# A change to a kernel

A Trainium2 kernel in Tile. Each change is traced through the code before it is run; then its result is given, and at the end why.

## The inputs

From the reference program:

~~~python
D_MODEL = 1024
BATCH = 1
SEQ = 1024
DEPTH = 1
HEAD_DIM = 64
D_ATTN = D_MODEL // 2
D_RWKV = D_MODEL - D_ATTN
D_MIX = D_ATTN + D_RWKV
N_ATTN_HEADS = D_ATTN // HEAD_DIM
N_RWKV_HEADS = D_RWKV // HEAD_DIM
DILATED_BRANCHES = ((128, 1), (512, 4), (2048, 16))
Q_BLOCK = 128
LORA_DECAY = 32
LORA_AAA = 32
LORA_MV = 32
LORA_GATE = 96
D_FF = 4 * D_MODEL
NORM_EPS = 1e-6
GN_EPS = 64e-5
N_SHIFT = 3 * D_RWKV + LORA_DECAY + LORA_AAA + LORA_GATE
N_COLS_FIRST = 3 * D_ATTN + N_SHIFT
N_COLS_REST = N_COLS_FIRST + LORA_MV
kernel_name = "hybrid_dilated_attn_rwkv7_sandwich"
_drawn_inputs = setup_inputs
def setup_inputs(seed: int = 0) -> dict:
    key = jax.random.key(seed)
    ks = iter(jax.random.split(key, 40))
    f32 = jnp.float32
    nrm = lambda shape, scale: jax.random.normal(next(ks), shape, f32) * scale
    gain = lambda shape: 1.0 + nrm(shape, 0.05)
    L1 = DEPTH - 1
    return {
        "x": nrm((BATCH, SEQ, D_MODEL), 1.0),
        "norm_mix_pre": gain((DEPTH, D_MODEL)),
        "norm_mix_post": gain((DEPTH, D_MODEL)),
        "norm_ffn_pre": gain((DEPTH, D_MODEL)),
        "norm_ffn_post": gain((DEPTH, D_MODEL)),
        "w_in_first": nrm((D_MODEL, N_COLS_FIRST), D_MODEL ** -0.5),
        "w_in_rest": nrm((L1, D_MODEL, N_COLS_REST), D_MODEL ** -0.5),
        "mu_shift": jax.random.uniform(next(ks), (DEPTH, N_SHIFT), f32),
        "mu_shift_mv": jax.random.uniform(next(ks), (L1, LORA_MV), f32),
        "attn_out_gain": gain((DEPTH, D_ATTN)),
        "decay_w0": jax.random.uniform(next(ks), (DEPTH, D_RWKV), f32, -5.0, 0.0),
        "decay_up": nrm((DEPTH, LORA_DECAY, D_RWKV), 0.5 * LORA_DECAY ** -0.5),
        "aaa_a0": nrm((DEPTH, D_RWKV), 0.1),
        "aaa_up": nrm((DEPTH, LORA_AAA, D_RWKV), 0.5 * LORA_AAA ** -0.5),
        "mv_v0": nrm((L1, D_RWKV), 0.5),
        "mv_up": nrm((L1, LORA_MV, D_RWKV), 0.5 * LORA_MV ** -0.5),
        "gate_up": nrm((DEPTH, LORA_GATE, D_RWKV), LORA_GATE ** -0.5),
        "k_k": 0.85 + nrm((DEPTH, D_RWKV), 0.1),
        "k_a": 1.0 + nrm((DEPTH, D_RWKV), 0.1),
        "r_k": nrm((DEPTH, N_RWKV_HEADS, HEAD_DIM), 0.1),
        "gn_w": gain((DEPTH, D_RWKV)),
        "gn_b": nrm((DEPTH, D_RWKV), 0.02),
        "w_out": nrm((DEPTH, D_MIX, D_MODEL), D_MIX ** -0.5),
        "w_ffn_up": nrm((DEPTH, D_MODEL, D_FF), D_MODEL ** -0.5),
        "w_ffn_down": nrm((DEPTH, D_FF, D_MODEL), D_FF ** -0.5),
    }
def setup_inputs(seed=0):
    import zlib
    import numpy as np
    out = dict(_drawn_inputs(seed))
    spreads = {}
    factors = {'decay_up': 5.252, 'aaa_a0': 3.836, 'gn_w': 3.302, 'gn_b': 8.0}
    for name, (base, spread) in spreads.items():
        noise = np.random.default_rng([zlib.crc32(name.encode()), seed]).standard_normal(out[name].shape)
        drawn = base * np.exp(spread * noise) if base else spread * noise
        out[name] = __import__('jax').numpy.asarray(drawn.astype(out[name].dtype))
    for name, factor in factors.items():
        out[name] = (out[name] * factor).astype(out[name].dtype)
    return out
~~~

## The kernel

This version passes the check below. Parts that the changes do not touch are left out, as marked.

~~~python
import math
import numpy as np
import concourse.bass as bass
import concourse.tile as tile
from concourse import mybir
F32 = mybir.dt.float32
F32R = mybir.dt.float32r
I32 = mybir.dt.int32
AF = mybir.ActivationFunctionType
OP = mybir.AluOpType
AX = mybir.AxisListType
PSUM = bass.MemoryType.PSUM
DRAM = bass.MemoryType.DRAM
P = 128
S = 1024
D = 1024
KB = D // P
NH = 8
DH = 64
CH = 64
DFF = 4 * D
NORM_EPS = 1e-6
GN_EPS = 64e-5
MAGIC = 0x5F3759DF
DECAY = 0.5 * math.exp(-0.5)
NEG = 1e30
XG = (0, 1, 0, 1, 1, 0, 1, 0)
PRI = (300, 600, 3500, 2500)
PC_GPRE, PC_GFFN, PC_GATT, PC_MU, PC_MUL = 0, 8, 16, 20, 32
PC_W0, PC_A0, PC_KK, PC_KA, PC_RK, PC_N = 34, 38, 42, 46, 50, 54
CC_ID, CC_BONE, CC_MASK, CC_MK32, CC_N = 0, 128, 130, 322, 386
def hybrid_kernel(tc, x, par, cst, strip, win, wup_lora, gup, gnwb, grow, wout, wup, wdown, out, dbg=None):
    nc = tc.nc
    PE, V, A, G = nc.tensor, nc.vector, nc.scalar, nc.gpsimd
    dbg = dbg or {}
    def mm(o, lhsT, rhs, start=True, stop=True):
        return PE.matmul(o, lhsT, rhs, start=start, stop=stop, skip_group_check=True)
    def mm3(o, lh, ll, rh, rl, start, stop):
        mm(o, lh, rh, start, False)
        mm(o, ll, rh, False, False)
        mm(o, lh, rl, False, stop)
    with (
        tc.tile_pool(name="const", bufs=1) as cp,
        tc.tile_pool(name="stage", bufs=2) as stg,
        tc.tile_pool(name="small", bufs=2) as sm,
        tc.tile_pool(name="psum", bufs=2, space=PSUM) as ps,
        tc.tile_pool(name="dram", bufs=1, space=DRAM) as dp,
    ):
        c = cp.tile([P, CC_N], F32, name="cst")
        pr = cp.tile([P, PC_N], F32, name="par")
# ... lines 51 to 53 left out
        def rsqrt(y, xin, n, nm, tg=""):
            p = xin.shape[0]
            ti = sm.tile([P, 16], I32, name=f"rsi_{nm}", tag="rsi" + tg)[:p, :n]
            m = sm.tile([P, 16], F32, name=f"rsm_{nm}", tag="rsm" + tg)[:p, :n]
            V.tensor_scalar(ti, xin.bitcast(I32), 1, None, op0=OP.logical_shift_right)
            V.tensor_scalar(y.bitcast(I32), ti, -1, MAGIC, op0=OP.mult, op1=OP.add)
            for _ in range(3):
                V.tensor_tensor(m, y, y, OP.mult)
                V.scalar_tensor_tensor(m, m, -0.5, xin, OP.mult, OP.mult)
                V.scalar_tensor_tensor(y, m, 1.5, y, OP.add, OP.mult)
        eps = cp.tile([P, 1], F32, name="eps")
        V.memset(eps, NORM_EPS)
        eps1 = cp.tile([P, 1], F32, name="eps1")
        A.activation(eps1, eps, AF.Sqrt)
        def rstd1(y, ssum, nm):
            sq_, v_, m = (sm.tile([P, 1], F32, name=f"r1{c_}_{nm}", tag="r1" + c_, bufs=4) for c_ in "svm")
            A.activation(sq_, ssum, AF.Sqrt, scale=1.0 / D, bias=eps)
            V.tensor_scalar(v_, ssum, -0.5 / D, -0.5 * NORM_EPS, op0=OP.mult, op1=OP.add)
            V.reciprocal(y, sq_)
            V.tensor_tensor(m, y, y, OP.mult)
            V.tensor_tensor(m, m, v_, OP.mult)
            V.scalar_tensor_tensor(y, m, 1.5, y, OP.add, OP.mult)
        r_d = dp.tile([S, 512], F32, name="r_d")
        a_d = dp.tile([S, 512], F32, name="a_d")
        g_d = dp.tile([S, 512], F32, name="g_d")
        x_d = dp.tile([S, D], F32, name="x_d")
        t_d = dp.tile([2, 512, S], F32, name="t_d")
        zs_d = dp.tile([24, P, S], F32, name="zs_d")
        n_d = [dp.tile([16, 4160], F32, name=f"n_d{i}") for i in range(3)]
        z_d = [dp.tile([16, 4160], F32, name=f"z_d{i}") for i in range(3)]
        u_d = [dp.tile([P, 16 * 512], F32, name=f"u_d{i}") for i in range(7)]
        t2_d = dp.tile([P, 16 * 512], F32, name="t2_d")
        left = tc.tile_pool(name="hT", bufs=1)
        hpool = left.__enter__()
        hT = hpool.tile([P, 2, KB, S], F32R, name="hT", tag="big")
        ev_ctx = tc.tile_pool(name="ev", bufs=2)
        evp = ev_ctx.__enter__()
        def gcopy(dst, src):
            G.tensor_scalar(dst, src, 1.0, 0.0, op0=OP.mult, op1=OP.add)
        def load_w(src, nm):
            raw = stg.tile([P, KB, P], F32, name=f"wr_{nm}", tag="wr")
            nc.sync.dma_start(raw, src)
            hi = stg.tile([P, KB, P], F32R, name=f"wh_{nm}", tag="wh")
            lo = stg.tile([P, KB, P], F32R, name=f"wl_{nm}", tag="wl")
            A.activation(hi, raw, AF.Copy)
            return raw, hi, lo
        wslab = lambda i: win[i].rearrange("p (k m) -> p k m", k=KB)
        def proj_mm(nm, hf, hi, lo):
            pz = ps.tile([P, 512], F32, name=f"z_{nm}_{hf}", tag="z")
            ts = slice(hf * 512, hf * 512 + 512)
            for k in range(KB):
                mm3(pz, hi[:, k, :], lo[:, k, :], hT[:, 0, k, ts], hT[:, 1, k, ts], k == 0, k == KB - 1)
            return pz
        def proj(nm, blk, evac):
            raw, hi, lo = load_w(wslab(blk), nm)
            G.tensor_tensor(lo, raw, hi.bitcast(F32), OP.subtract)
            for hf in range(2):
                evac(hf, proj_mm(nm, hf, hi, lo))
        l0_ctx = tc.tile_pool(name="lora0", bufs=1, side="right")
        l0 = l0_ctx.__enter__()
        mu1 = cp.tile([P, 14], F32, name="mu1")
        zl = l0.tile([P, S], F32, name="zl")
        z2 = l0.tile([32, S + 1], F32, name="z2")
        with tc.tile_pool(name="xin", bufs=1, side="right") as xp:
            ss = cp.tile([P, 8], F32, name="ss0")
            rstd = cp.tile([P, 8], F32, name="rstd0")
            gpre = xp.tile([P, D], F32, name="gpre")
            one = l0.tile([1, P], F32, name="one")
            V.memset(one, 1.0)
            xs = {}
            def load_x(t):
                xs[t] = xp.tile([P, D], F32, name=f"x{t}")
                nc.sync.dma_start(xs[t], x[t * P:(t + 1) * P, :])
            def norm_x(t):
                xt, tt = xs[t], slice(t * P, (t + 1) * P)
                sq = xp.tile([P, D], mybir.dt.bfloat16, name=f"xsq{t}", tag="sq")
                A.activation(sq, xt, AF.Square, accum_out=ss[:, t:t + 1])
                if XG[t]:
                    xg = xp.tile([P, D], F32, name=f"xg{t}", tag="xg", bufs=2)
                    G.tensor_tensor(xg, xt, gpre, OP.mult)
                rstd1(rstd[:, t:t + 1], ss[:, t:t + 1], f"x{t}")
                if XG[t]:
                    V.tensor_scalar(xt, xg, rstd[:, t:t + 1], None, op0=OP.mult)
                else:
                    V.scalar_tensor_tensor(xt, xt, rstd[:, t:t + 1], gpre, OP.mult, OP.mult)
                for q in range(2):
                    tag = ("w", "w") if t % 2 == 0 else ("a", "b")
                    pt = ps.tile([P, 4, P], F32, name=f"xT{t}_{q}", tag=tag[q], bufs=2 if tag[q] == "w" else 1)
                    for b in range(4):
                        kb = 4 * q + b
                        PE.transpose(pt[:, b, :], xt[:, kb * P:(kb + 1) * P], ident)
                    qs = slice(4 * q, 4 * q + 4)
                    A.activation(hT[:, 0, qs, tt], pt, AF.Copy)
                    V.tensor_tensor(hT[:, 1, qs, tt], pt, hT[:, 0, qs, tt].bitcast(F32), OP.subtract)
            def shift_evac(dst, pz, hf, mu, mu_1, carry):
                o = hf * 512
                A.activation(dst[:, o:o + 512], pz, AF.Copy, scale=mu_1)
                if hf == 0:
                    V.tensor_scalar(carry, pz[:, 511:512], mu, None, op0=OP.mult)
                else:
                    V.tensor_tensor(dst[:, o:o + 1], dst[:, o:o + 1], carry, OP.add)
                V.scalar_tensor_tensor(dst[:, o + 1:o + 512], pz[:, 0:511], mu, dst[:, o + 1:o + 512], OP.mult, OP.add)
# ... lines 156 to 158 left out
            for hf in range(2):
                pg = ps.tile([P, 512], F32, name=f"gp{hf}", tag="z")
# ... lines 161 to 176 left out
            cl = sm.tile([P, 1], F32, name="carl", tag="carry")
            V.memset(z2[:, 0:1], 0.0)
            def low1(hf):
                shift_evac(zl, proj_mm("L1", hf, hi1, lo1), hf, pr[:, PC_MUL:PC_MUL + 1], mu1[:, 12:13], cl)
            def low2(hf):
                pz = ps.tile([P, 512], F32, name=f"z_L2_{hf}", tag="z")
                ts = slice(hf * 512, hf * 512 + 512)
                for k in range(KB):
                    for q in range(2):
                        mm(pz, hi2[:, k, :], hT[:, q, k, ts], k == 0 and q == 0, k == KB - 1 and q == 1)
                zt = xp.tile([32, 512], F32, name=f"zt{hf}", tag="zt")
                A.activation(zt, pz[32:64, :], AF.Copy)
                V.tensor_tensor(z2[:, 1 + hf * 512:513 + hf * 512], pz[0:32, :], zt, OP.add)
            pz = ps.tile([P, 512], F32, name="z_L1_0", tag="z")
# ... lines 191 to 202 left out
            scanm = l0.tile([P, S], F32, name="scanm")
            G.memset(scanm, 1.0)
            G.memset(scanm[:, 0:S:64], 0.0)
            lur = l0.tile([P, 2, 512], F32, name="lur")
            for r in range(4):
                nc.sync.dma_start(lur[32 * r:32 * r + 32], wup_lora)
            luh = l0.tile([P, 2, 512], F32R, name="luh")
            LU = l0.tile([P, 2, 512], F32R, name="LU")
            gr = l0.tile([P, 512], F32, name="gr")
# ... lines 212 to 214 left out
            gh = l0.tile([P, 512], F32R, name="gh")
            gl = l0.tile([P, 512], F32R, name="gl")
# ... lines 217 to 221 left out
            zero = l0.tile([P, 520], F32, name="zero")
# ... lines 223 to 226 left out
            TW = l0.tile([P, S], F32R, name="TW")
            TA = l0.tile([P, S], F32R, name="TA")
            th = l0.tile([32, S], F32, name="th")
            xa0 = l0.tile([32, S], F32, name="xa0")
# ... lines 231 to 238 left out
        w0h = cp.tile([P, 8], F32, name="w0h")
        V.tensor_scalar(w0h, pr[:, PC_W0:PC_W0 + 8], 0.5, None, op0=OP.mult)
        ka2 = cp.tile([P, 8], F32, name="ka2")
        V.tensor_scalar(ka2[:, 0:4], pr[:, PC_KA:PC_KA + 4], 0.5, None, op0=OP.mult)
        V.tensor_scalar(ka2[:, 4:8], pr[:, PC_KA:PC_KA + 4], -0.5, 1.0, op0=OP.mult, op1=OP.add)
        mk32 = cp.tile([P, 64], I32, name="mk32")
        V.tensor_copy(mk32, c[:, CC_MK32:CC_MK32 + 64])
        with tc.tile_pool(name="lora", bufs=1, side="right") as lp:
            for b in range(4):
                for q, T_ in ((0, TW), (1, TA)):
                    tl2 = lp.tile([P, S], F32, name=f"tl{b}_{q}", tag="tl2", bufs=2)
                    for hf in range(2):
                        pw = ps.tile([P, 512], F32, name=f"pw_{b}_{q}_{hf}", tag="w")
                        mm(pw, LU[:, q, b * P:(b + 1) * P], T_[:, hf * 512:hf * 512 + 512])
                        A.activation(tl2[:, hf * 512:hf * 512 + 512], pw, AF.Tanh, scale=0.5, bias=w0h[:, 4 * q + b:4 * q + b + 1])
                    if q == 0:
                        G.tensor_scalar(tl2, tl2, 1.0, 1.0, op0=OP.mult, op1=OP.add)
                        cm = lp.tile([P, S], F32, name=f"cm{b}", tag="cm")
# ... lines 257 to 259 left out
            sg = lp.tile([P, S], F32, name="sg")
# ... lines 261 to 267 left out
            sgh = lp.tile([P, S], F32R, name="sgh")
            sgl = lp.tile([P, S], F32R, name="sgl")
            A.activation(sgh, sg, AF.Copy)
            V.tensor_tensor(sgl, sg, sgh.bitcast(F32), OP.subtract)
            for t in range(8):
                pg = ps.tile([P, 512], F32, name=f"g{t}", tag="w")
                tt = slice(t * P, (t + 1) * P)
                mm3(pg, sgh[:, tt], sgl[:, tt], gh, gl, True, True)
                go = lp.tile([P, 512], F32, name=f"go{t}", tag="go", bufs=2)
                A.activation(go, pg, AF.Copy)
                nc.scalar.dma_start(g_d[t * P:(t + 1) * P, :], go)
        l0_ctx.__exit__(None, None, None)
        rk_ctx = tc.tile_pool(name="rwkv", bufs=1, side="right")
        rp = rk_ctx.__enter__()
        def d_full(d, h):
            v = d[h * 8:h * 8 + 8]
            return bass.AP(tensor=v.tensor, offset=v.offset, ap=[[64, 64], [4160, 8], [1, 64]])
        def d_blk(d):
            v = d[0:16]
            return bass.AP(tensor=v.tensor, offset=v.offset, ap=[[1040, 64], [64, 16], [1, 16]])
        NC8 = 8
        NBUF = 2
        own = (slice(0, 64), slice(64, 128))
        def names(B, qt):
            nm = f"{B}_{qt}"
            def t5(name, tag=None, bufs=1):
                return rp.tile([P, 512], F32, name=f"{name}_{nm}", tag=tag or name, bufs=bufs)
            def t8(name, tag=None, bufs=1):
                return rp.tile([P, NC8, 64], F32, name=f"{name}_{nm}", tag=tag or name, bufs=bufs)
            def bank(name, tag, shape=(P, NC8, 64), bufs=1):
                return ps.tile(list(shape), F32, name=f"{name}_{nm}", tag=tag, bufs=bufs)
            return nm, slice(qt * 256, qt * 256 + 256), slice(2 * B * P, 2 * (B + 1) * P), t5, t8, bank
        c3 = lambda ap: ap.rearrange("p (c t) -> p c t", c=NC8)
        fl = lambda ap: ap.rearrange("p a t -> p (a t)")
# ... lines 302 to 305 left out
        def stage_a(B, qt):
            nm, ts, bs, t5, t8, bank = names(B, qt)
            col = lambda base, a: pr[:, base + 2 * B + a:base + 2 * B + a + 1]
            cum, k_, tha, r_ = t5("cum"), t5("kz"), t5("tha"), t5("rz")
# ... lines 310 to 313 left out
            Pt = rp.tile([P, NC8, 65], F32, name=f"P_{nm}", tag="P")
# ... lines 315 to 318 left out
            Pc = sm.tile([P, NC8], F32, name=f"Pc_{nm}", tag="Pc", bufs=4)
            G.tensor_scalar(Pc, Pt[:, :, 64], 1.0, 0.0, op0=OP.mult, op1=OP.add)
            sq = t5("sq")
            for a, hv in enumerate(halves):
                A.activation(sq[:, hv], k_[:, hv], AF.Square, scale=col(PC_KK, a))
            pst = bank("pst", "a", (P, 512))
            for t in range(4):
                mm(pst[:, 2 * t:2 * t + 2], sq[:, t * P:(t + 1) * P], bone)
            n1 = sm.tile([P, 8], F32, name=f"n1_{nm}", tag="n1")
            n2 = sm.tile([P, 8], F32, name=f"n2_{nm}", tag="n2")
# ... lines 329 to 331 left out
            V.tensor_copy(nb.rearrange("p (a c) -> p a c", c=64), n2.unsqueeze(2).to_broadcast([P, 8, 64]))
            pn = bank("pn", "a", (P, 512))
            for t in range(4):
                PE.transpose(pn[:, t * P:(t + 1) * P], nb[:, t * P:(t + 1) * P], ident)
            kk = t5("kk")
            for a, hv in enumerate(halves):
                V.scalar_tensor_tensor(kk[:, hv], k_[:, hv], col(PC_KK, a), pn[:, hv], OP.mult, OP.mult)
            AM = rp.tile([P, NC8, 3, 64], F32, name=f"AM_{nm}", tag="AM", bufs=3)
            K3 = rp.tile([P, NC8, 3, 64], F32, name=f"K3_{nm}", tag="K3")
# ... lines 341 to 353 left out
            RBK = rp.tile([P, 2, NC8, 64], F32, name=f"RBK_{nm}", tag="RBK", bufs=3)
            N = t8("N", bufs=2)
            mb = lambda i, sl: mask[sl, i:i + 1, :].to_broadcast([sl.stop - sl.start, 4, 64])
            lo, hi, al = own[0], own[1], slice(0, 128)
            for g in range(2):
                cs = slice(4 * g, 4 * g + 4)
                p0, p1 = (ps.tile([P, 4, P], F32, name=f"p{h}_{nm}_{g}", tag="w") for h in range(2))
# ... lines 361 to 375 left out
            bon = sm.tile([P, 8], F32, name=f"bon_{nm}", tag="bon", bufs=4)
            pb = bank("pb", "a", (P, 512))
            for t in range(4):
                mm(pb[:, 2 * t:2 * t + 2], r_[:, t * P:(t + 1) * P], bone)
            V.tensor_copy(bon, pb[:, 0:8])
            TK = rp.tile([P, 2, NC8, 64], F32, name=f"TK_{nm}", tag="TK", bufs=3)
            for h in range(2):
                pt = bank(f"ptk{h}", "a")
                for cc in range(NC8):
                    PE.transpose(pt[:, cc], fl(K3[own[h], cc, h:h + 2]), ident[own[h], own[h]])
                A.activation(TK[:, h], pt, AF.Copy)
            return dict(AM=AM, RBK=RBK, N=N, TK=TK, bon=bon, Pc=Pc)
        def stage_b(B, qt, st):
            nm, ts, bs, t5, t8, bank = names(B, qt)
            N = st["N"]
            nd, zd = n_d[(4 * B + qt) % 3], z_d[(4 * B + qt) % 3]
            Gt = rp.tile([64, 16, 16], F32, name=f"G_{nm}", tag="G", bufs=2)
            nc.sync.dma_start(Gt, d_blk(nd))
            Zt = rp.tile([64, 16, 16], F32, name=f"Zt_{nm}", tag="Zt")
# ... lines 395 to 398 left out
            tmp = rp.tile([64, 256], F32, name=f"tmp_{nm}", tag="tmp")
# ... lines 400 to 406 left out
            Z = t8("Z", bufs=2)
            for h in range(2):
                nc.sync.dma_start(Z[own[h]], d_full(zd, h))
            X, W = t8("X"), t8("W")
            V.transpose(fl(X), fl(Z))
            pu = bank("qu1", "b")
            for cc in range(NC8):
                for h in (0, 64):
                    mm(pu[h:h + 64, cc], N[h:h + 64, cc], X[h:h + 64, cc])
            A.activation(W, pu, AF.Copy)
            pu = bank("qu2", "b")
            for cc in range(NC8):
                for h in (0, 64):
                    mm(pu[h:h + 64, cc], W[h:h + 64, cc], Z[h:h + 64, cc])
            V.copy_predicated(Z, mk32.unsqueeze(1).to_broadcast([P, NC8, 64]), pu)
            V.transpose(fl(X), fl(Z))
            pu = bank("qu3", "b", (P, NC8, 32))
            for cc in range(NC8):
                for h in (0, 64):
                    mm(pu[h + 32:h + 64, cc], N[h:h + 32, cc, 32:64], X[h:h + 32, cc, 0:32])
            for h in (0, 64):
                A.activation(W[h + 32:h + 64, :, 0:32], pu[h + 32:h + 64], AF.Copy)
            pu = bank("qu4", "b", (P, NC8, 32))
            for cc in range(NC8):
                for h in (0, 64):
# ... lines 432 to 435 left out
        def stage_c(B, qt, st, prev):
            nm, ts, bs, t5, t8, bank = names(B, qt)
            AM, RBK, TK, Z, bon, Pc = (st[k] for k in ("AM", "RBK", "TK", "Z", "bon", "Pc"))
            v_ = t5("vz")
            nc.sync.dma_start(two(v_), slabs(8 + 2 * B, ts))
            HV = rp.tile([P, 2, NC8, 64], F32, name=f"HV_{nm}", tag="HV")
            VU = rp.tile([P, 2, NC8, 64], F32, name=f"VU_{nm}", tag="VU")
            pv = bank("pv", "y", (P, 4, 2, 64))
            for t in range(4):
                PE.transpose(fl(pv[:, t]), v_[:, t * P:(t + 1) * P], ident)
            mv = sm.tile([P, 4, 2], F32, name=f"mv_{nm}", tag="mv")
            V.tensor_reduce(fl(mv), pv.rearrange("p t h c -> p (t h) c"), axis=AX.X, op=OP.add)
            V.tensor_scalar(fl(mv), fl(mv), 1.0 / DH, None, op0=OP.mult)
            bv = rp.tile([P, 2, 2 * P], F32, name=f"bv_{nm}", tag="bv")
# ... lines 450 to 458 left out
            for h in range(2):
                if prev is None:
                    G.memset(HV[own[h], h, 0:8:4, :], 0.0)
                else:
                    A.activation(HV[own[h], h, 0:8:4, :], prev[own[h]], AF.Copy)
            nxt = rp.tile([P, 2, 64], F32, name=f"Hn_{nm}", tag="Hn", bufs=2) if qt < 3 else None
            for ci in range(4):
                pc = ps.tile([P, 3, 2, 64], F32, name=f"pc_{nm}_{ci}", tag="c", bufs=1)
# ... lines 467 to 469 left out
                Rt = sm.tile([P, 2, 64], F32, name=f"R_{nm}_{ci}", tag="R")
# ... lines 471 to 479 left out
                HP = sm.tile([P, 2, 64], F32, name=f"HP_{nm}_{ci}", tag="HP")
                for a, h, cc in cs:
                    hs = own[h]
                    A.activation(HP[hs, a], HV[hs, h, cc, :], AF.Copy, scale=Pc[hs, cc:cc + 1])
                    dst = nxt[hs, a] if ci == 3 else HV[hs, h, cc + 1, :]
                    V.scalar_tensor_tensor(dst, pc[hs, 2, a], Pc[hs, cc:cc + 1], HP[hs, a], OP.mult, OP.add)
            py = [ps.tile([P, 4, 64], F32, name=f"py{h}_{nm}", tag="w") for h in range(2)]
# ... lines 487 to 497 left out
            ysq = rp.tile([P, 2, 4, 64], F32, name=f"ysq_{nm}", tag="ysq")
            for h in range(2):
                A.activation(ysq[:, h], py[h], AF.Square)
            vr = sm.tile([P, 8], F32, name=f"vr_{nm}", tag="vr")
            rs = sm.tile([P, 8], F32, name=f"rs_{nm}", tag="rs")
# ... lines 503 to 505 left out
            yo = rp.tile([P, 2, 2 * P], F32, name=f"yo_{nm}", tag="yo")
# ... lines 507 to 509 left out
            gg = rp.tile([P, 2, 2 * P], F32, name=f"gg_{nm}", tag="gg")
            nc.sync.dma_start(gg, g_d[ts, bs].rearrange("(t p) c -> p t c", p=P))
            gn = rp.tile([P, 2, 2 * P], F32, name=f"gn_{nm}", tag="gn")
# ... lines 513 to 520 left out
        def proj_spill(nm, i, shift):
            last = [None]
            def ev(hf, pz):
                zt_ = evp.tile([P, 512], F32, name=f"ev_{nm}_{hf}", tag="ev", bufs=3)
                if shift:
                    zb = evp.tile([P, 513], F32, name=f"eb_{nm}_{hf}", tag="eb")
                    if hf == 0:
                        G.memset(zb[:, 0:1], 0.0)
                    else:
                        gcopy(zb[:, 0:1], last[0][:, 512:513])
                    last[0] = zb
                    A.activation(zb[:, 1:513], pz, AF.Copy, scale=pr[:, PC_MU + i:PC_MU + i + 1])
                    A.activation(zt_, pz, AF.Copy, scale=mu1[:, i:i + 1])
                    G.tensor_tensor(zt_, zt_, zb[:, 0:512], OP.add)
                else:
                    A.activation(zt_, pz, AF.Copy)
                nc.sync.dma_start(zs_d[i, :, hf * 512:hf * 512 + 512], zt_)
# ... lines 538 to 544 left out
        for n in range(10):
# ... lines 546 to 551 left out
            if 0 <= n - 2 < 8:
                with tc.high_priority(offset=PRI[2]):
                    H = stage_c(*units[n - 2], state.pop(n - 2), H)
            for u in inproj[3 * n + 4:min(3 * n + 7, 18)]:
                proj_spill(*u)
        rk_ctx.__exit__(None, None, None)
        ev_ctx.__exit__(None, None, None)
        ev_ctx = tc.tile_pool(name="ev2", bufs=2)
        evp = ev_ctx.__enter__()
        w2_ctx = tc.tile_pool(name="w2", bufs=4, side="right")
        w2p = w2_ctx.__enter__()
        at_ctx = tc.tile_pool(name="attn", bufs=2, side="right")
        ap_ = at_ctx.__enter__()
        sq4 = cp.tile([P, 4, 8], F32, name="sq4")
        sa = cp.tile([P, 2, 8], F32, name="sa")
        stripT = ap_.tile([P, S], F32, name="stripT", bufs=1)
        nc.sync.dma_start(stripT, strip)
        def attn_pair(p):
            QS, KH, KL = [], [], []
            for h in range(2):
                qr = ap_.tile([P, S], F32, name=f"qr{p}_{h}", tag="raw")
                for d in range(2):
                    nc.sync.dma_start(qr[own[d]], zs_d[12 + p, h * 64:h * 64 + 64, :])
                qs = ap_.tile([P, S], F32R, name=f"qs{p}_{h}", tag="qs")
# ... lines 576 to 578 left out
            for h in range(2):
                kr = ap_.tile([P, S], F32, name=f"kr{p}_{h}", tag="raw")
                for d in range(2):
                    nc.sync.dma_start(kr[own[d]], zs_d[16 + p, h * 64:h * 64 + 64, :])
                kh = ap_.tile([P, S], F32R, name=f"kh{p}_{h}", tag="kh")
                kl = ap_.tile([P, S], F32R, name=f"kl{p}_{h}", tag="kl")
# ... lines 585 to 588 left out
            vT = ap_.tile([P, S], F32, name=f"vT{p}", tag="raw")
            nc.sync.dma_start(vT, zs_d[20 + p])
            Vt = ap_.tile([P, 8, P], F32, name=f"Vt{p}", tag="Vt", bufs=1)
            for q in range(2):
                pt = ps.tile([P, 4, P], F32, name=f"vt{p}_{q}", tag="yb"[q], bufs=1)
                for t in range(4):
                    PE.transpose(pt[:, t], vT[:, (4 * q + t) * P:(4 * q + t + 1) * P], ident)
                A.activation(Vt[:, 4 * q:4 * q + 4, :], pt, AF.Copy)
            den = sm.tile([P, 8, 2], F32, name=f"den{p}", tag="den")
            rden = sm.tile([P, 8, 2], F32, name=f"rden{p}", tag="rden")
            pend = []
            def av(po, i, ii, PTs):
                for h in range(2):
                    for j in range(i + 1):
                        mm(po[:, ii, h], PTs[h][:, j], Vt[:, j, h * 64:h * 64 + 64], j == 0, j == i)
            for qg in range(2):
                po = ps.tile([P, 4, 2, 64], F32, name=f"po{p}_{qg}", tag="by"[qg], bufs=1)
                for ii in range(4):
# ... lines 607 to 609 left out
                    for h in range(2):
                        Sx = ap_.tile([P, S], F32, name=f"S{p}_{i}_{h}", tag="Sx", bufs=3)
                        mn = sm.tile([P, 2], F32, name=f"mn{p}_{i}_{h}", tag="mn", bufs=4)
                        nbk = 1 if w <= 512 else 2
                        for k in range(nbk):
                            lo, hi = 512 * k, min(w, 512 * k + 512)
                            pS = ps.tile([P, 512], F32, name=f"pS{p}_{i}_{h}_{k}", tag="w")
# ... lines 617 to 619 left out
                            V.tensor_tensor_reduce(Sx[:, lo:hi], pS[:, :hi - lo], stripT[:, so:so + hi - lo], 1.0,
                                                   3e38 if k == 0 else mn[:, 0:1], OP.add, OP.min,
                                                   accum_out=mn[:, k:k + 1])
                        A.activation(Sx[:, :w], Sx[:, :w], AF.Exp, scale=-1.0, bias=mn[:, nbk - 1:nbk],
                                     accum_out=den[:, i, h:h + 1])
                        PT = ap_.tile([P, 8, P], F32, name=f"PT{p}_{i}_{h}", tag="PT", bufs=4)
                        for k in range(nbk):
                            nb_ = min(4, i + 1 - 4 * k)
                            pt = ps.tile([P, 4, P], F32, name=f"pT{p}_{i}_{h}_{k}", tag="ac"[k], bufs=1)
                            for j in range(nb_):
                                PE.transpose(pt[:, j], Sx[:, (4 * k + j) * P:(4 * k + j + 1) * P], ident)
                            if k == 0:
                                A.activation(PT[:, 0:nb_], pt[:, 0:nb_], AF.Copy)
                            else:
                                V.tensor_copy(PT[:, 4:4 + nb_], pt[:, 0:nb_])
                        PTs.append(PT)
# ... lines 636 to 640 left out
                ao = ap_.tile([P, 4, 2, 64], F32, name=f"ao{p}_{qg}", tag="ao", bufs=1)
# ... lines 642 to 645 left out
                sqa = ap_.tile([P, 4, P], F32, name=f"sqa{p}_{qg}", tag="sqa", bufs=1)
                A.activation(sqa, ao.rearrange("p t h c -> p t (h c)"), AF.Square)
                V.tensor_reduce(sq4[:, p, 4 * qg:4 * qg + 4], sqa, axis=AX.X, op=OP.add)
        WO = {}
        def load_wo(k, pool, tag):
            raw = stg.tile([P, D], F32, name=f"wo{k}", tag="wr")
            nc.sync.dma_start(raw, wout[k * P:(k + 1) * P, :])
            w = WO[k] = pool.tile([P, 2, D], F32R, name=f"WO{k}", tag=tag, bufs=4)
            if k < 4:
                ga = pr[:, PC_GATT + k:PC_GATT + k + 1]
                A.activation(w[:, 0], raw, AF.Copy, scale=ga)
                V.scalar_tensor_tensor(w[:, 1], raw, ga, w[:, 0].bitcast(F32), OP.mult, OP.subtract)
            else:
                A.activation(w[:, 0], raw, AF.Copy)
                G.tensor_tensor(w[:, 1], raw, w[:, 0].bitcast(F32), OP.subtract)
        for p in range(3):
            with tc.high_priority(offset=PRI[3]):
                attn_pair(p)
            if p == 0:
                for u in inproj[18:]:
                    proj_spill(*u)
            else:
                load_wo(2 + 2 * p, w2p, "w2")
                load_wo(3 + 2 * p, w2p, "w2")
        ev_ctx.__exit__(None, None, None)
        left.__exit__(None, None, None)
        if "R" in dbg:
            nc.sync.dma_start(dbg["R"], r_d)
        tp_ctx = tc.tile_pool(name="tcomb", bufs=1)
        tp = tp_ctx.__enter__()
        mix_ctx = tc.tile_pool(name="mix", bufs=2)
        mp = mix_ctx.__enter__()
        for k in range(4):
            load_wo(k, tp, "woA")
        gpM = mp.tile([P, D], F32, name="gpM", bufs=1)
        nc.sync.dma_start(gpM, grow[1:2, :].to_broadcast([P, D]))
        gF = mp.tile([P, D], F32, name="gF", bufs=1)
        nc.sync.dma_start(gF, grow[2:3, :].to_broadcast([P, D]))
        BF = mybir.dt.bfloat16
        ORD = [0, 4, 1, 5, 2, 6, 3, 7]
        def half_t(t, m, g, tag):
            pt = ps.tile([P, 4, P], F32, name=f"mxt{g}{t}", tag=tag, bufs=2 if tag in "zw" else 1)
            for j in range(4):
                PE.transpose(pt[:, j], m[:, j * P:(j + 1) * P], ident)
            mx = stg.tile([P, 2, 4, P], F32R, name=f"mx{g}{t}", tag="wh" if g == "r" else "wl")
            A.activation(mx[:, 0], pt, AF.Copy)
            V.tensor_tensor(mx[:, 1], pt, mx[:, 0].bitcast(F32), OP.subtract)
            return mx
        def half_r(t, tag):
            m = w2p.tile([P, 512], F32, name=f"mr{t}", tag="mr", bufs=1)
            nc.sync.dma_start(m, r_d[t * P:(t + 1) * P, :])
            return half_t(t, m, "r", tag)
        def half_a(t, tag):
            m = mp.tile([P, 512], F32, name=f"ma{t}", tag="ma")
            nc.sync.dma_start(m, a_d[t * P:(t + 1) * P, :])
            A.activation(m, m, AF.Copy, scale=sa[:, 1, t:t + 1])
            return half_t(t, m, "a", tag)
        def half_mm(t, pm, mx, k0, first, last):
            for n in range(2):
                ns = slice(n * 512, n * 512 + 512)
                for k in range(4):
                    w = WO[k0 + k]
                    mm3(pm[n], mx[:, 0, k], mx[:, 1, k], w[:, 0, ns], w[:, 1, ns], first and k == 0, last and k == 3)
        def mix_x1(t, pm, y=None):
            tt = slice(t * P, (t + 1) * P)
            xt = stg.tile([P, D], F32, name=f"xr{t}", tag="wr")
            nc.sync.dma_start(xt, x[tt, :])
            st = sm.tile([P, 8], F32, name=f"st{t}", tag="st", bufs=4)
            jm = mp.tile([P, D], BF, name=f"jm{t}", tag="jh", bufs=1)[:, 0:512]
            if y is None:
                y = mp.tile([P, D], F32, name=f"y{t}", tag="y")
                src = pm
            else:
                src = [y[:, n * 512:n * 512 + 512] for n in range(2)]
                for n in range(2):
# ... lines 721 to 730 left out
            jh = mp.tile([P, D], BF, name=f"jh{t}", tag="jh", bufs=1)
            A.activation(jh, y, AF.Square, accum_out=st[:, 5:6])
            rstd1(st[:, 6:7], st[:, 5:6], f"h{t}")
            yg = mp.tile([P, D], F32, name=f"yg{t}", tag="yg")
# ... lines 735 to 737 left out
        def mix_h2(t, yg):
            h = t // 4
            qs = slice((t % 4) * P, (t % 4 + 1) * P)
            f = lambda z: z[:, :, qs]
            pt = []
            for q in range(2):
                pt.append(ps.tile([P, 4, P], F32, name=f"h2t{t}_{q}", tag="cy"[q], bufs=1))
                for j in range(4):
                    PE.transpose(pt[q][:, j], yg[:, (4 * q + j) * P:(4 * q + j + 1) * P], ident)
            for q in range(h, 2):
                A.activation(HB[q, h][:, 0, :, qs], pt[q], AF.Copy)
            if h == 0:
                for q in range(2):
                    V.tensor_tensor(HB[q, 0][:, 1, :, qs], pt[q], HB[q, 0].bitcast(F32)[:, 0, :, qs], OP.subtract)
                return
            B11, B21 = HB[0, 0].bitcast(F32), HB[1, 0].bitcast(F32)
            V.tensor_tensor(f(T1), pt[0], B11[:, 0, :, qs], OP.subtract)
            V.tensor_tensor(f(T1), f(T1), B11[:, 1, :, qs], OP.subtract)
            V.tensor_tensor(f(T2), pt[1], f(T1), OP.subtract)
            V.tensor_tensor(HB[1, 1][:, 1, :, qs], pt[1], HB[1, 1].bitcast(F32)[:, 0, :, qs], OP.subtract)
            V.tensor_tensor(f(T3), f(T2), B11[:, 0, :, qs], OP.subtract)
            V.tensor_tensor(f(T3), f(T3), B11[:, 1, :, qs], OP.subtract)
            V.tensor_tensor(f(T4), B21[:, 0, :, qs], f(T2), OP.subtract)
            V.tensor_tensor(f(T4), B21[:, 1, :, qs], f(T4), OP.add)
        def pm_new(t, tags):
            return [ps.tile([P, 512], F32, name=f"pm{t}_{n}", tag=tags[n], bufs=2 if tags[n] in "zw" else 1) for n in range(2)]
        with tc.high_priority(offset=PRI[3]):
            attn_pair(3)
        rx, part, pms = {0: half_r(ORD[0], "z"), 1: half_r(ORD[1], "z")}, {}, {}
        for i in range(2):
            pr_ = pm_new(ORD[i], "zz")
            half_mm(ORD[i], pr_, rx.pop(i), 4, True, True)
            part[i] = mp.tile([P, D], F32, name=f"y{ORD[i]}", tag="y")
            for n in range(2):
                A.activation(part[i][:, n * 512:n * 512 + 512], pr_[n], AF.Copy)
            if i == 0:
                rx[2] = half_r(ORD[2], "z")
        pms[2] = pm_new(ORD[2], "zz")
        half_mm(ORD[2], pms[2], rx.pop(2), 4, True, False)
        V.tensor_reduce(sa[:, 0, :], sq4.rearrange("q p t -> q t p"), axis=AX.X, op=OP.add)
        V.tensor_scalar(sa[:, 0, :], sa[:, 0, :], 1.0 / 512, NORM_EPS, op0=OP.mult, op1=OP.add)
        rsqrt(sa[:, 1, :], sa[:, 0, :], 8, "a", "wa")
        at_ctx.__exit__(None, None, None)
        if "A" in dbg:
            nc.sync.dma_start(dbg["A"], a_d)
        h2_ctx = tc.tile_pool(name="h2", bufs=1, side="right")
        h2p = h2_ctx.__enter__()
        HB = {(q, h): h2p.tile([P, 2, 4, 512], F32R, name=f"HB{q}{h}") for q, h in ((0, 0), (1, 0), (1, 1))}
        T2, T1, T3, T4 = (h2p.tile([P, 4, 512], F32, name=f"T{k}", tag="T", bufs=5) for k in (2, 1, 3, 4))
        ygs = {}
        ax = {0: half_a(ORD[0], "a")}
        pms[0] = pm_new(ORD[0], "ww")
        pms[1] = pm_new(ORD[1], "bc")
        for i in range(8):
            if i < 7:
                ax[i + 1] = half_a(ORD[i + 1], "a")
            half_mm(ORD[i], pms[i], ax.pop(i), 0, i < 2, True)
            if i in (2, 3):
                mix_h2(ORD[i - 2], ygs.pop(i - 2))
            ygs[i] = mix_x1(ORD[i], pms.pop(i), part.get(i))
            if 2 < i + 1 < 8:
                pms[i + 1] = pm_new(ORD[i + 1], "wz"[i % 2] * 2)
                half_mm(ORD[i + 1], pms[i + 1], rx.pop(i + 1), 4, True, False)
            if 2 < i + 2 < 8:
                rx[i + 2] = half_r(ORD[i + 2], "b")
            if 3 <= i < 7:
                mix_h2(ORD[i - 1], ygs.pop(i - 1))
        NPR = 16
        XT, YT, ZT = "zzww", "ab", "cy"
        op2 = lambda w, o: tuple((w[q] if isinstance(w, list) else w[:, q])[:, o * 512:o * 512 + 512].rearrange("p (k m) -> p k m", k=4) for q in range(2))
        def bank(nm, tag):
            return ps.tile([P, 512], F32, name=nm, tag=tag, bufs=2 if tag in "zw" else 1)
        def split_w(raw, nm, E=V):
            w = w2p.tile([P, 2, D], F32R, name=f"wo{nm}", tag="w2", bufs=4)
            n = raw.shape[1]
            A.activation(w[:, 0, 0:n], raw, AF.Copy)
            E.tensor_tensor(w[:, 1, 0:n], raw, w[:, 0, 0:n].bitcast(F32), OP.subtract)
            return w
        def up_raw(cb, nm):
            raw = stg.tile([P, D], F32, name=f"wr_up{nm}", tag="wr")
            nc.sync.dma_start(raw, wup[cb])
            return raw
        def up_rest(j, r1, r2):
            s21 = stg.tile([P, D], F32, name=f"s21_{j}", tag="wh")
            s34 = stg.tile([P, D], F32, name=f"s34_{j}", tag="wl")
            h = (slice(0, 512), slice(512, 1024))
            V.tensor_tensor(s21[:, h[1]], r2[:, h[0]], r2[:, h[1]], OP.add)
            V.tensor_tensor(s21[:, h[0]], s21[:, h[1]], r1[:, h[0]], OP.subtract)
            w2_ = split_w(s21, f"2_{j}")
            V.tensor_tensor(s34[:, h[0]], r1[:, h[0]], r2[:, h[0]], OP.subtract)
            V.tensor_tensor(s34[:, h[1]], r1[:, h[1]], s21[:, h[0]], OP.subtract)
            w3_ = split_w(s34, f"3_{j}")
            w4_ = split_w(r2[:, h[1]], f"4_{j}")
            return op2(w2_, 0), op2(w2_, 1), op2(w3_, 0), op2(w3_, 1), op2(w4_, 0)
        def prod(pz, a, b, start):
            for k in range(4):
                mm3(pz, a[0][:, k], a[1][:, k], b[0][:, k], b[1][:, k], start and k == 0, k == 3)
        HQ = {k: (v[:, 0], v[:, 1]) for k, v in HB.items()}
        XB, s1s, c11 = {}, {}, {}
        def up_first(j, w):
            XB[j] = bank(f"X{j}", XT[j % 4])
            prod(XB[j], op2(w, 0), HQ[0, 0], True)
            y = bank(f"Y{j}", YT[j % 2])
            prod(y, op2(w, 1), HQ[1, 0], True)
            s1s[j] = y
        W1 = {}
        for j in range(2):
            W1[j] = split_w(up_raw(2 * j, f"e{j}"), f"1_{j}")
        mix_h2(ORD[6], ygs.pop(6))
        up_first(0, W1[0])
        up_first(1, W1[1])
        TS = {k: [t] for k, t in ((2, T2), (1, T1), (3, T3), (4, T4))}
        early_, late = slice(0, 384), slice(384, 512)
        for k, v in TS.items():
            v.append(tp.tile([P, 4, 512], F32R, name=f"T{k}h", tag="woA", bufs=4))
            A.activation(v[1][:, :, early_], v[0][:, :, early_], AF.Copy)
        def t_low(k, qs, E):
            raw, hi, lo = TS[k]
            E.tensor_tensor(lo[:, :, qs], raw[:, :, qs], hi.bitcast(F32)[:, :, qs], OP.subtract)
        new_low = lambda k: TS[k].append(h2p.tile([P, 4, 512], F32R, name=f"T{k}l", tag="T", bufs=5))
        new_low(2)
        t_low(2, early_, V)
        ws0 = up_rest(0, up_raw(0, "a0"), up_raw(1, "b0"))
        raw = up_raw(4, "e2")
        W1[2] = [stg.tile([P, D], F32R, name=f"w12{q}", tag=("wh", "wl")[q]) for q in range(2)]
        A.activation(W1[2][0], raw, AF.Copy)
        V.tensor_tensor(W1[2][1], raw, W1[2][0].bitcast(F32), OP.subtract)
        mix_h2(ORD[7], ygs.pop(7))
        for k, v in TS.items():
            A.activation(v[1][:, :, late], v[0][:, :, late], AF.Copy)
            if k == 2:
                t_low(2, late, V)
            else:
                new_low(k)
                t_low(k, slice(0, 512), V)
        HT = {k: v[1:] for k, v in TS.items()}
        mix_ctx.__exit__(None, None, None)
        if "x1" in dbg:
            nc.sync.dma_start(dbg["x1"], x_d)
        with tc.tile_pool(name="ffn", bufs=1) as fp:
            def evac(nm, src, add=None):
                u = fp.tile([P, 512], F32, name=f"u{nm}", tag="uq", bufs=8)
                r = fp.tile([P, 512], F32, name=f"r{nm}", tag="r", bufs=2)
                if add is not None:
                    V.tensor_tensor(u, src, add, OP.add)
                    src = u
                A.activation(r, src, AF.Relu)
                V.scalar_tensor_tensor(u, src, 0.0, r, OP.max, OP.mult)
                return u
            def keep(nm, src):
                s = fp.tile([P, 512], F32, name=nm, tag="cp", bufs=3)
                A.activation(s, src, AF.Copy)
                return s
            def spill(i, j, t):
                nc.sync.dma_start(u_d[i][:, j * 512:j * 512 + 512], t)
            def first_out(j):
                s1 = keep(f"s1_{j}", XB[j])
                return evac(f"11_{j}", s1s[j], s1)
            def up_last(j, ws, c11):
                X = XB[j]
                s2, s1, s3, s4, a22 = ws
                prod(X, s2, HT[2], False)
                Z = bank(f"Z{j}", ZT[j % 2])
                prod(Z, s1, HT[1], True)
                U2 = keep(f"U2_{j}", X)
                prod(X, s3, HT[3], False)
                s5 = keep(f"s5_{j}", Z)
                prod(Z, s4, HQ[1, 1], False)
                c22 = evac(f"22_{j}", X, s5)
                spill(0, j, c11)
                spill(6, j, c22)
                prod(X, a22, HT[4], False)
                c12 = evac(f"12_{j}", Z, U2)
                S = [fp.tile([P, 512], F32, name=f"S{k}_{j}", tag="uq", bufs=8) for k in (1, 2, 3, 4)]
                V.tensor_tensor(S[0], c12, c22, OP.add)
                V.tensor_tensor(S[1], S[0], c11, OP.subtract)
                V.tensor_tensor(S[2], c11, c12, OP.subtract)
                c21 = evac(f"21_{j}", X)
                V.tensor_tensor(S[3], c21, S[1], OP.subtract)
                for i, t in ((3, S[0]), (2, S[1]), (4, S[2]), (1, c21), (5, S[3])):
                    spill(i, j, t)
            up_first(2, W1[2])
            c11s = {j: first_out(j) for j in range(2)}
            for j in range(NPR):
                if j == 0:
                    ws = ws0
                elif j < 3:
                    r1 = up_raw(2 * j, f"a{j}")
                    r2 = up_raw(2 * j + 1, f"b{j}")
                    ws = up_rest(j, r1, r2)
                    if j >= 2:
                        c11s[j] = first_out(j)
                else:
                    r1 = up_raw(2 * j, f"a{j}")
                    r2 = up_raw(2 * j + 1, f"b{j}")
                    W1[j] = split_w(r1, f"1_{j}")
                    ws = up_rest(j, r1, r2)
                    up_first(j, W1[j])
                    c11s[j] = first_out(j)
                up_last(j, ws, c11s.pop(j))
        h2_ctx.__exit__(None, None, None)
        tp_ctx.__exit__(None, None, None)
        wd4 = wdown.rearrange("(j f p) d -> p j f d", f=2, p=P)
        with tc.tile_pool(name="ffd", bufs=1) as fp:
            gpF = fp.tile([P, D], F32, name="gpF")
            nc.sync.dma_start(gpF, grow[3:4, :].to_broadcast([P, D]))
            E1, E2, E3 = ([fp.tile([P, 512], F32, name=f"E{k}_{q}") for q in range(4)] for k in (1, 2, 3))
            st = fp.tile([P, 8, 4], F32, name="stF")
            def wq(nm, F_, Dh, g, tag):
                r = stg.tile([P, 2, 512], F32, name=nm, tag=tag)
                nc.sync.dma_start(r, wd4[:, 2 * g:2 * g + 2, F_, Dh * 512:Dh * 512 + 512])
                return r
            def w_raw(i, g):
                nm = f"{i}_{g}"
                gs = slice(g * 1024, g * 1024 + 1024)
                if i in (0, 1, 5):
                    F_, Dh = {0: (0, 0), 1: (1, 0), 5: (1, 1)}[i]
                    return wq(f"wd{nm}", F_, Dh, g, "wh")
                if i in (2, 3):
                    w = wq(f"wd{nm}", 0, 1, g, "wh")
                    b = wq(f"we{nm}", 0, 0, g, "wl")
                    (G if i == 2 else V).tensor_tensor(w, w, b, OP.subtract)
                    if i == 2:
                        b = wq(f"wf{nm}", 1, 1, g, "wl")
                        V.tensor_tensor(w, b, w, OP.subtract)
                        nc.sync.dma_start(t2_d[:, gs], w.rearrange("p a b -> p (a b)"))
                    return w
                w = wq(f"wd{nm}", 1, {4: 1, 6: 0}[i], g, "wh")
                if i == 4:
                    b = wq(f"we{nm}", 0, 1, g, "wl")
                else:
                    b = stg.tile([P, 2, 512], F32, name=f"we{nm}", tag="wl")
                    nc.sync.dma_start(b.rearrange("p a b -> p (a b)"), t2_d[:, gs])
                V.tensor_tensor(w, w, b, OP.subtract)
                return w
            def group(i, g):
                ur = stg.tile([P, D], F32, name=f"ur{i}_{g}", tag="wr")
                nc.sync.dma_start(ur, u_d[i][:, g * 1024:g * 1024 + 1024])
                wr = w_raw(i, g).rearrange("p a b -> p (a b)")
                return split_w(ur, f"u{i}_{g}"), split_w(wr, f"w{i}_{g}")
            def down(pb, i, gs, start, last):
                ops = [group(i, g) for g in gs]
                for q in range(4):
                    for g, (u, w) in zip(gs, ops):
                        for j in range(2):
                            us = slice(j * 512 + q * P, j * 512 + (q + 1) * P)
                            js = slice(j * 512, j * 512 + 512)
                            mm3(pb[q], u[:, 0, us], u[:, 1, us], w[:, 0, js], w[:, 1, js],
                                start and g == 0 and j == 0, g == 7 and j == 1)
            def square(src, t, n):
                jk = fp.tile([P, 512], mybir.dt.bfloat16, name=f"jf{t}_{n}", tag="jf", bufs=1)
                A.activation(jk, src, AF.Square, accum_out=st[:, t, n:n + 1])
            def final(t, c, n0):
                xt = fp.tile([P, D], F32, name=f"xf{t}", tag="xf", bufs=3)
                nc.sync.dma_start(xt, x_d[t * P:(t + 1) * P, :])
                V.tensor_tensor(st[:, t, 2:3], st[:, t, 0:1], st[:, t, 1:2], OP.add)
                rstd1(st[:, t, 3:4], st[:, t, 2:3], f"f{t}")
                for n in range(2):
                    ns = slice(n * 512, n * 512 + 512)
                    V.scalar_tensor_tensor(xt[:, ns], c[n], st[:, t, 3:4], xt[:, ns], OP.mult, OP.add)
                    nc.sync.dma_start(out[t * P:(t + 1) * P, ns], xt[:, ns])
            gn = (gpF[:, 0:512], gpF[:, 512:1024])
            XB_ = [bank(f"dX{q}", "zzab"[q]) for q in range(4)]
            YB_ = [bank(f"dY{q}", "wwcy"[q]) for q in range(4)]
            for s, (i, bx) in enumerate(((0, "X"), (1, "Y"), (2, "X"), (3, "Z"), (4, "X"), (5, "Z"), (6, "X"))):
                if i == 3:
                    YB_ = [bank(f"dZ{q}", "wwcy"[q]) for q in range(4)]
                pb = XB_ if bx == "X" else YB_
                start = i in (0, 1, 3)
                if i < 6:
                    for g in range(8):
                        down(pb, i, [g], start, False)
                else:
                    for g in range(6):
                        down(pb, i, [g], start, False)
                    down(pb, i, [6, 7], start, True)
                for q in range(4):
# ... lines 1015 to 1020 left out
                    elif i in (1, 4, 5):
# ... lines 1022 to 1026 left out
                        if i == 5:
                            final(t, (E1[q], E2[q]), 0)
                    else:
                        square(pb[q], 4 + q, 0)
                        c = E1[q]
                        V.tensor_tensor(c, pb[q], gn[0], OP.mult)
                        final(4 + q, (c, E3[q]), 0)
        w2_ctx.__exit__(None, None, None)
def host_layout(inp):
    f = lambda n: np.asarray(inp[n])
# ... lines 1037 to 1058 left out
    cst[:, CC_MASK:CC_MASK + 192] = np.tile(m3, (2, 1, 1)).reshape(P, 192)
# ... lines 1060 to 1062 left out
    cst[:, CC_MK32:CC_MK32 + 64] = np.tile(m32, (2, 1))
# ... lines 1064 to 1069 left out
    blocks = [tile_w(w[:, 3072:3200]), tile_w(np.tile(w[:, 3200:3232], (1, 4))), tile_w(w[:, 1536:3072]), tile_w(w[:, :1536])]
# ... lines 1071 to 1079 left out
_INS = ["x", "par", "cst", "strip", "win", "wup_lora", "gup", "gnwb", "grow", "wout", "wup", "wdown"]
def kernel(**inputs):
# ... lines 1082 to 1086 left out
    for name in _INS:
        a = np.ascontiguousarray(t[name])
        arrays[f"in_{name}_dram"] = a
        args.append(nc.dram_tensor(f"in_{name}_dram", a.shape, mybir.dt.from_np(a.dtype), kind="ExternalInput").ap())
    args.append(nc.dram_tensor("out_0_dram", (S, D), F32, kind="ExternalOutput").ap())
# ... lines 1092 to 1096 left out
~~~

## The check

Each version is built for the chip and then run in the instruction-level simulator with its race detector on. The run must end, and the outputs must be finite and agree with the reference within bounds. A version can fail by a data race, a semaphore race, a deadlock, NaN or inf, wrong values, a read of memory that it has not written, or a refusal by the build. The simulator fills memory that was never written with NaN and refuses most reads of bytes that still belong to an earlier tile. Tile gives a tile its slot at its first write; tiles of one tag take their slots in the order in which the code first writes them, while other ready work may be reordered; a deadlock over slots is found when the kernel is built.

## Change 1, to the kernel above

~~~diff
--- before.py
+++ after.py
@@ -788,6 +788,8 @@
         ax = {0: half_a(ORD[0], "a")}
         pms[0] = pm_new(ORD[0], "ww")
         pms[1] = pm_new(ORD[1], "bc")
+        pe_order = tc.manual_schedule(engines={mybir.EngineType.PE})
+        pe_order.__enter__()
         for i in range(8):
             if i < 7:
                 ax[i + 1] = half_a(ORD[i + 1], "a")
@@ -862,6 +864,7 @@
         W1[2] = [stg.tile([P, D], F32R, name=f"w12{q}", tag=("wh", "wl")[q]) for q in range(2)]
         A.activation(W1[2][0], raw, AF.Copy)
         V.tensor_tensor(W1[2][1], raw, W1[2][0].bitcast(F32), OP.subtract)
+        up_first(2, W1[2])
         mix_h2(ORD[7], ygs.pop(7))
         for k, v in TS.items():
             A.activation(v[1][:, :, late], v[0][:, :, late], AF.Copy)
@@ -916,7 +919,6 @@
                 V.tensor_tensor(S[3], c21, S[1], OP.subtract)
                 for i, t in ((3, S[0]), (2, S[1]), (4, S[2]), (1, c21), (5, S[3])):
                     spill(i, j, t)
-            up_first(2, W1[2])
             c11s = {j: first_out(j) for j in range(2)}
             for j in range(NPR):
                 if j == 0:
@@ -935,6 +937,7 @@
                     up_first(j, W1[j])
                     c11s[j] = first_out(j)
                 up_last(j, ws, c11s.pop(j))
+            pe_order.__exit__(None, None, None)
         h2_ctx.__exit__(None, None, None)
         tp_ctx.__exit__(None, None, None)
         wd4 = wdown.rearrange("(j f p) d -> p j f d", f=2, p=P)
~~~

### Trace

1. The hunks, in order.
   - Hunk 1 opens `tc.manual_schedule(engines={mybir.EngineType.PE})` before the `for i in range(8)` mix loop. From here TensorE instructions keep the written order; other engines are not named.
   - Hunk 2 adds `up_first(2, W1[2])` between the split of `W1[2]` and `mix_h2(ORD[7], ...)`. PSUM tags: X2 in `XT[2]`="w", Y2 in `YT[0]`="a".
   - Hunk 3 removes the same call from the head of the `ffn` pool block.
   - Hunk 4 closes the manual schedule after the `NPR` loop.

2. Operands of the moved call. It reads `W1[2][0]` and `[1]`, written just above by `A.activation` and `V.tensor_tensor`. It also reads HB[0,0] and HB[1,0]. Are these complete? `mix_h2` fills HB[q,0] only for `h == 0`, t = 0..3. ORD is [0,4,1,5,2,6,3,7], so index 6 is t=3, and `mix_h2(ORD[6], ...)` precedes `up_first(0)`. ORD[7] is t=7 and writes HB[1,1] and T1..T4. No operand is early; dtype and shape are unchanged.

3. Does the written PE order work in the mix loop?
   - i=0: half_a(ORD[1]) takes "a" after the A and V reads of the first transpose; half_mm(0) follows.
   - i=1: half_mm(1) fills banks b and c, `mix_x1` evacuates them, then half_r(ORD[3]) takes b.
   - i=2: `mix_h2` of yg 0 precedes yg 2 (bufs 2); pms[3] takes w after pms[0] was read.
   - i=4: yg 4 takes the slot of yg 2, already transposed at i=3.
   - i=7: yg 7 takes the slot of yg 5, transposed at i=6. Left over are yg 6 and yg 7.

   Every predecessor is released by code written earlier, as far as the printed lines of `mix_x1` show.

4. Slots for up_first(0), (1), (2). X0 and X1 take both z slots, Y0 takes a, Y1 takes b. X2 takes a w slot, last held by pms[7], which `mix_x1(ORD[7])` evacuates; that needs no later PE work. Y2 needs tag "a", and `bank` gives it bufs=1. Y0 holds that slot.

5. Who releases Y0? `s1s[0]` is read only by `evac(f"11_{j}", s1s[j], s1)` in `first_out(0)`, written later inside the `ffn` block. Its instructions are on A and V, which may be scheduled ahead of their written place. So Y0 behind a later reader is not by itself a cycle. The question is whether that reader can run without PE work written after Y2.

6. Inputs of `first_out(0)`: X0, finished by up_first(0), and Y0. Outputs: `s1_0` (tag cp), u (tag uq) and r (tag r), all in `tc.tile_pool(name="ffn", bufs=1)`. That pool opens after `mix_ctx.__exit__`, on the same left side above `tcomb`, and so takes over the bytes of `mix`.

7. When are the bytes of `mix` free? The last user of `mix` is yg 7, read by `PE.transpose(pt[q][:, j], yg[...], ident)` in `mix_h2(ORD[7], ...)`. Before the change up_first(2) was written after those transposes, and PE could be reordered. Now the eight transposes follow the Y2 matmuls and PE is pinned. The chain: Y2's first matmul waits for Y0's release; Y0's release waits for `evac 11_0`; that needs tiles in `ffn`; `ffn` needs `mix` given up; `mix` needs the ORD[7] transposes; those sit behind Y2 on PE.

8. Could the addresses miss each other? `ffn` needs 8 + 2 + 3 tiles of 2 KiB, 26 KiB. `mix` as printed holds gpM 4, gF 4, y 8, ma 4, jh 2, yg 8: 30 KiB. In call order yg lies at 22 to 30 KiB and r of `ffn` at 22 to 26. With alternating slots yg 7 would be at 26 to 30, outside `ffn`. Step 7's chain therefore closes if the handover is per pool, or if slots or tags are laid out otherwise; with purely per-byte waits and this layout it may escape. The printed code does not settle it, and `mix_x1` is partly left out.

9. The rest under PE order.
   - Y3 takes b after `first_out(1)`, and Y4 takes a after `first_out(2)`, both earlier in code.
   - The w2 tag: w4_0 takes w1_0's slot after up_first(0), w2_1 takes w1_1's.
   - T1l takes T2's slot after `t_low(2, late)`.
   - Z0 takes c after the h2 transposes are read.
   - `s21_2` takes `s21_1`'s slot, or `W1[2]`'s after up_first(2).
   - In `up_last(0)` the third product waits for `keep(U2_0)`, an A read of finished X0.

   No other cycle appears, and values are unchanged.

10. Weighing. Data, operands and values stay sound. The one serious fault is the wait circle of steps 4 to 7: pinned Y2 matmuls in the single "a" slot, ahead of the transposes that let `mix` go, while the only reader of Y0 writes into `ffn`. It would be met when slots are handed out at build. Step 8 leaves a real escape, so the forecast is a deadlock, held with moderate confidence.

Verdict before the run: it deadlocks (chance of passing: 27 in 100).

### Result

The version deadlocked.

~~~text
DeadlockException: Deadlock detected!
Tile Y2_8583 (needed by I-8584, InstMatmult from kernel.py::37) is waiting for a slot of tag 'a' of pool 'psum' (bufs=1); all of that tag's slots are held by Y0_8496.
Tile wo3_1_8751 (needed by I-8752, InstActivation from kernel.py::815) is waiting for a slot of tag 'w2' of pool 'w2' (bufs=4); all of that tag's slots are held by wo2_0_8553, wo2_1_8746, wo3_0_8558, wo4_0_8561.
Tile wr_upb2_8853 (needed by I-8854, InstDMACopy from kernel.py::820) is waiting for a slot of tag 'wr' of pool 'stage' (bufs=2); all of that tag's slots are held by wr_upa2_8851, wr_upb1_8740.
If the tiles on a line above must be live at the same time, raise bufs= for their tag or give some of them another tag.
  line 1095, in kernel: with tile.TileContext(nc) as tc:
~~~

## Trying a fix

Step 7 found it: `Y2_8583`, tag "a", bufs=1, waits for `Y0_8496`, and `wo3_1_8751` and `wr_upb2_8853` queue behind unfinished products. Written after `mix_h2(ORD[7], ...)`, the moved call lets the pinned transposes free `mix` before Y2, yet stays ahead of the `ffn` block.

~~~diff
--- before.py
+++ after.py
@@ -865,6 +865,6 @@
         A.activation(W1[2][0], raw, AF.Copy)
         V.tensor_tensor(W1[2][1], raw, W1[2][0].bitcast(F32), OP.subtract)
+        mix_h2(ORD[7], ygs.pop(7))
         up_first(2, W1[2])
-        mix_h2(ORD[7], ygs.pop(7))
         for k, v in TS.items():
             A.activation(v[1][:, :, late], v[0][:, :, late], AF.Copy)
~~~

The eight transposes use tags "c" and "y", not "a", so they run before Y2 waits. `mix` can then end, `first_out(0)` gets its `ffn` tiles on A and V, and Y0 is released. `up_last(0)` follows and frees the w2 slots. No tile, tag or operand changes. The remaining risk is a second circle later in the pinned `NPR` loop; recounting Z, w2, wr, uq and cp slots shows none. Chance of passing: 86 in 100.

The patched version passed the check.

The pass confirms that the order of `up_first(2, W1[2])` and the ORD[7] transposes was the fault; it does not show how bytes pass from `mix` to `ffn`, and the patched version was not run on a chip. The patch cures the fault, with no order added. It gives up running X2 and Y2 ahead of the eight transposes: TensorE's written order is again the kernel's own, now pinned. No other printed place needs the same mend.

## Why change 1 failed

The rule that decides is one of slots and engine order: a tag with bufs=1 passes to its next tile only after the previous tile's last reader, and a pinned TensorE cannot run later work while it waits. So a reader that depends on later TensorE work closes a circle. Before the change `up_first(2)` stood after the ORD[7] transposes, and TensorE was not pinned.

On a chip. The build stops while the instructions are being ordered, so no program exists and nothing reaches a chip.

The trace in hindsight. The forecast of the trace was right, and steps 4 to 7 decided it. The message confirms the link from Y2 to Y0; it does not print the link through `mix` and `ffn`, which the pass of the patched version supports. Recounted, and holding: `mix` 30 KiB, `ffn` 26 KiB, eight transposes in `mix_h2(ORD[7], ...)`, and wo2_1 in w1_1's slot, as the held list agrees. Step 8 left an escape by byte layout, with `mix_x1` partly unprinted; the result settles that the build found none, but not how the handover is tracked. Step 9's finding of no other cycle is borne out by the patched version.

To carry over. When an engine is pinned to written order and a matmul group is moved earlier, follow each tag whose slots are all held to the readers of the tile that must give up its slot. Then check whether such a reader depends on work now behind the moved group on the pinned engine, be it through its inputs, through the slots of its output tiles or, as here, through a pool whose space only that work frees.
